# A change to a kernel

A Trainium2 kernel in raw Bass. Each change is traced through the code before it is run; then its result is given, and at the end why.

## The inputs

From the reference program:

~~~python
D_MODEL = 1024
BATCH = 1
SEQ = 512
DEPTH = 2
HEAD_DIM = 64
MLA_HEADS = 8
MLA_NOPE = 64
MLA_ROPE = 32
MLA_V = 64
MLA_Q_LORA = 384
MLA_KV_LORA = 256
ROPE_THETA = 10000.0
MOBA_HEADS = 8
MOBA_BLOCK = 256
MOBA_TOPK = 3
MOBA_QCHUNK = 32
SB_HEADS = 16
Q_BLOCK = 128
NUM_BUCKETS = 32
MAX_DISTANCE = 128
RMS_EPS = 1e-6
D_FF = -(-8 * D_MODEL // (3 * 256)) * 256
N_EVEN = (DEPTH + 1) // 2
N_ODD = DEPTH // 2
AB_IN = MLA_Q_LORA + MLA_KV_LORA + MLA_ROPE + 3 * MOBA_HEADS * HEAD_DIM
AB_OUT = MLA_HEADS * MLA_V + MOBA_HEADS * HEAD_DIM
SB_WIDTH = SB_HEADS * HEAD_DIM
kernel_name = 'hybrid_mla_moba_stickbreaking'
_drawn_inputs = setup_inputs
def setup_inputs(seed: int = 0) -> dict:
    key = jax.random.key(seed)
    ks = jax.random.split(key, 17)
    def nrm(k, shape, fan_in):
        return jax.random.normal(k, shape, jnp.float32) * (fan_in ** -0.5)
    def gain(k, shape):
        return 1.0 + 0.05 * jax.random.normal(k, shape, jnp.float32)
    return {
        'x': jax.random.normal(ks[0], (BATCH, SEQ, D_MODEL), jnp.float32),
        'mix_pre_g': gain(ks[1], (DEPTH, D_MODEL)),
        'mix_post_g': gain(ks[2], (DEPTH, D_MODEL)),
        'ffn_pre_g': gain(ks[3], (DEPTH, D_MODEL)),
        'ffn_post_g': gain(ks[4], (DEPTH, D_MODEL)),
        'ab_w_in': nrm(ks[5], (N_EVEN, D_MODEL, AB_IN), D_MODEL),
        'mla_q_norm_g': gain(ks[6], (N_EVEN, MLA_Q_LORA)),
        'mla_w_uq': nrm(ks[7], (N_EVEN, MLA_Q_LORA, MLA_HEADS * (MLA_NOPE + MLA_ROPE)), MLA_Q_LORA),
        'mla_kv_norm_g': gain(ks[8], (N_EVEN, MLA_KV_LORA)),
        'mla_w_ukv': nrm(ks[9], (N_EVEN, MLA_KV_LORA, MLA_HEADS * (MLA_NOPE + MLA_V)), MLA_KV_LORA),
        'ab_w_out': nrm(ks[10], (N_EVEN, AB_OUT, D_MODEL), AB_OUT),
        'rel_bias': 0.5 * jax.random.normal(ks[11], (NUM_BUCKETS, MOBA_HEADS), jnp.float32),
        'sb_w_qkv': nrm(ks[12], (N_ODD, D_MODEL, 3 * SB_WIDTH), D_MODEL),
        'sb_w_out': nrm(ks[13], (N_ODD, SB_WIDTH, D_MODEL), SB_WIDTH),
        'ffn_w_gate_up': nrm(ks[14], (DEPTH, D_MODEL, 2 * D_FF), D_MODEL),
        'ffn_w_down': nrm(ks[15], (DEPTH, D_FF, D_MODEL), D_FF),
    }
def setup_inputs(seed=0):
    import zlib
    import numpy as np
    out = dict(_drawn_inputs(seed))
    spreads = {}
    factors = {}
    for name, (base, spread) in spreads.items():
        noise = np.random.default_rng([zlib.crc32(name.encode()), seed]).standard_normal(out[name].shape)
        drawn = base * np.exp(spread * noise) if base else spread * noise
        out[name] = jnp.asarray(drawn.astype(out[name].dtype))
    for name, factor in factors.items():
        out[name] = (out[name] * factor).astype(out[name].dtype)
    return out
~~~

## The kernel

This version passes the check below. Parts that the changes do not touch are left out, as marked.

~~~python
import math
from contextlib import ExitStack
import numpy as np
import concourse.bass as bass
from concourse import mybir
F32 = mybir.dt.float32
F32R = mybir.dt.float32r
BF16 = mybir.dt.bfloat16
ALU = mybir.AluOpType
ACT = mybir.ActivationFunctionType
P = 128
T = 512
TT = T // P
D = 1024
KD = D // P
# ... lines 16 to 19 left out
HD = 64
ROPE = 32
QL, KVL = 384, 256
KQ, KKV = QL // P, KVL // P
MLA_QH = HD + ROPE
MLA_SCALE = float(MLA_QH) ** -0.5
SCALE = float(HD) ** -0.5
# ... lines 27 to 33 left out
COL_AT = {0: 0, 1: 512, 3: 896, 2: 1024}
CW = 1280
NSLOT = 3
AHEAD = 2
# ... lines 38 to 41 left out
CH_GU0 = CH_OUT0 + KD
CH_DN0 = CH_GU0 + 2 * KF
CH_SB = CH_DN0 + 3 * KD
CH_OUT1 = CH_SB + 3 * SB_PAIRS
CH_GU1 = CH_OUT1 + KD
# ... lines 47 to 49 left out
G_MIX_PRE, G_MIX_POST, G_FFN_PRE, G_FFN_POST, G_Q, G_KV, G_ROWS = 0, 16, 32, 48, 64, 67, 69
def rope_tables():
    half = ROPE // 2
# ... lines 53 to 65 left out
class Chunk:
    def __init__(self, c0, i=0, per=0):
        assert per % NSLOT == 0
        self.c0, self.i, self.per = c0, i, per
        self.slot = c0 % NSLOT
        self.turn = c0 // NSLOT + i * (per // NSLOT)
        self.n = c0 + i * per
    def later(self, k):
        return Chunk(self.c0 + k, self.i, self.per)
# ... lines 75 to 86 left out
def bass_hybrid_two_layers(nc, x, mix_pre_g, mix_post_g, ffn_pre_g, ffn_post_g, ab_w_in,
# ... lines 88 to 96 left out
    for it in items:
        if it[0] not in ("mv", "bv"):
            split_order[it[:3]] = len(split_order)
    inner_order = {}
    for it in items:
# ... lines 102 to 113 left out
    with ctx:
        def sem(name):
            return ctx.enter_context(nc.semaphore(name))
        def sb(stack, name, shape, dt=F32):
            return stack.enter_context(nc.sbuf_tensor(name, shape, dt))
        hT = sb(ctx, "residual", [P, KD, T])
        uh = sb(ctx, "u_hi", [P, KD, T], F32R)
        with ExitStack() as s:
            F = sb(s, "block_out", [P, KD, T])
        ul = sb(ctx, "u_lo", [P, KD, T], F32R)
        raw = sb(ctx, "w_raw", [P, NSLOT, 1024])
        wh = sb(ctx, "w_hi", [P, NSLOT, 1024], F32R)
        wl = sb(ctx, "w_lo", [P, NSLOT, 1024], F32R)
        ident = sb(ctx, "ident", [P, P])
        ones = sb(ctx, "ones", [P, P])
# ... lines 129 to 133 left out
        gains = sb(ctx, "gains", [P, G_ROWS])
        r_pre = sb(ctx, "r_pre", [P, T])
        r_post = sb(ctx, "r_post", [P, T])
        acc = sb(ctx, "sq_sum", [P, T])
        sqt = sb(ctx, "sq_tile", [P, T])
        diag = sb(ctx, "diag", [P, TT, P])
        tf = sb(ctx, "tf", [P, 2, T])
        rms = sb(ctx, "rms", [P, TT])
        rinv = sb(ctx, "rinv", [P, TT])
        ssx = sb(ctx, "ssx", [P, TT])
        eps_t = sb(ctx, "eps", [P, 1])
        with ExitStack() as at0:
# ... lines 146 to 165 left out
            with ExitStack() as s:
# ... lines 167 to 173 left out
                r_q = sb(s, "r_q", [P, T])
                r_kv = sb(s, "r_kv", [P, T])
                rt = sb(s, "rope_tmp", [P, 2, T])
            with ExitStack() as s:
                oBh = sb(s, "oB_hi", [P, 4, T], F32R)
                oBl = sb(s, "oB_lo", [P, 4, T], F32R)
                bias = sb(s, "bias", [P, 2, T])
# ... lines 181 to 189 left out
        with ExitStack() as s:
# ... lines 191 to 193 left out
            sq = [sb(s, f"sb_{n}", [P, 2, T], F32R) for n in ("q_hi", "q_lo", "k_hi", "k_lo")]
            lsp = sb(s, "softplus", [P, CW])
            nsh = sb(s, "nsp_hi", [P, CW], F32R)
            nsl = sb(s, "nsp_lo", [P, CW], F32R)
# ... lines 198 to 203 stand in the diff
        def banks(b):
            return ps[:, b:b + 3, :].rearrange("p b n -> p (b n)")
        SC, PT, O_BANK, P_BANK = banks(0), banks(3), 6, 7
# ... lines 207 to 211 left out
        w_hi, w_lo, w_used = sem("w_hi_done"), sem("w_lo_done"), sem("w_used")
        consts_ready = sem("consts_ready")
        tri_ready = sem("tri_ready")
        tri_r_ready = sem("tri_rounded")
        x_in = [sem(f"x_in{n}") for n in range(TT)]
        gains_in, tables_in, bias_in_sbuf = sem("gains_in"), sem("tables_in"), sem("bias_tables_in")
        gains_tr, gains_ready = sem("gains_transposed"), sem("gains_ready")
# ... lines 219 to 224 stand in the diff
        in_scaled = sem("latent_scaled")
        lat_hi, lat_ready = sem("latent_hi"), sem("latent_ready")
        brow_mm, brow_sb, brow_out = sem("bias_rows_mm"), sem("bias_rows_sbuf"), sem("bias_rows_dram")
        bias_in = [sem(f"bias_in{n}") for n in range(2)]
        pj_mm, pj_read, pj_hi, pj_lo = sem("proj_product"), sem("proj_bank_read"), sem("proj_hi"), sem("proj_lo")
        rp_sw, rp_cos, rp_sin, rp_done = sem("rope_swapped"), sem("rope_cos"), sem("rope_sin"), sem("rope_done")
# ... lines 231 to 235 left out
        f_read = sem("f_read")
        res_t, res_h = sem("branch_scaled"), sem("residual_added")
        gu_read = sem("gate_up_read")
        silu_done, act_mul = sem("silu_done"), sem("hidden_done")
        hid_hi, hid_lo = sem("hidden_hi_done"), sem("hidden_lo_done")
        v0_ready, v1_ready = sem("v_pad_ready"), sem("v1_pad_ready")
        qj_mm, qj_read, qj_hi, qj_lo = sem("sb_product"), sem("sb_bank_read"), sem("sb_hi"), sem("sb_lo")
        z_done, z_min, z_exp, z_ln = sem("z_done"), sem("z_clamped"), sem("z_exp"), sem("z_ln")
        ns_f, ns_hi, ns_lo = sem("softplus_ready"), sem("softplus_hi"), sem("softplus_lo")
# ... lines 245 to 250 stand in the diff
            stride = stride or cols
            dst = raw[:, c.slot, 0:kt * stride].rearrange("p (k n) -> p k n", k=kt)[:, :, 0:cols]
            sp.dma_start(dst, src.rearrange("(k p) n -> p k n", p=P)).then_inc(raw_in[c.slot], 16)
# ... lines 254 to 256 left out
        def width(c):
# ... lines 258 to 263 left out
        def split_hi(act, c, also=None):
            if c.c0 >= CH_END:
                return
            if also:
                act.wait_ge(*also)
            act.wait_ge(raw_in[c.slot], 16 * (c.turn + 1))
            if c.c0 >= NSLOT:
                act.wait_ge(w_used, c.n - NSLOT + 1)
            w = width(c.c0)
            act.activation(wh[:, c.slot, 0:w], raw[:, c.slot, 0:w], ACT.Copy).then_inc(w_hi, 1)
        def split_lo(dve, c):
            if c.c0 >= CH_END:
                return
            dve.wait_ge(w_hi, c.n + 1)
            w = width(c.c0)
            dve.tensor_tensor(wl[:, c.slot, 0:w], raw[:, c.slot, 0:w], wh[:, c.slot, 0:w].bitcast(F32),
                              ALU.subtract).then_inc(w_lo, 1)
        def mm3(o, lh, ll, rh, rl, start, stop):
            nc.tensor.matmul(o, lh, rh, start=start, stop=False, skip_group_check=True)
            nc.tensor.matmul(o, lh, rl, start=False, stop=False, skip_group_check=True)
            return nc.tensor.matmul(o, ll, rh, start=False, stop=stop, skip_group_check=True)
        def project(pe, o, c, kt, stride, at, m, xh, xl, first=0, total=None, x_ready=None):
            total = total or kt
            for k in range(kt):
                if x_ready:
                    pe.wait_ge(x_ready[0], x_ready[1] + k + 1)
                s = slice(k * stride + at, k * stride + at + m)
# ... lines 291 to 325 stand in the diff
                    act.wait_ge(st_sum, k - 1)
                act.activation(acc[:, :], src, ACT.Square).then_inc(sq_ready, 1)
            else:
                if AD0[k] + n > 1:
                    act.wait_ge(sq_added, AD0[k] + n - 1)
                act.activation(sqt[:, :], src, ACT.Square).then_inc(sq_ready, 1)
        def add_squares(pool, n, k):
            pool.wait_ge(sq_ready, SQ0[k] + n + 1)
# ... lines 334 to 344 stand in the diff
            at = 0
            total = sum(kt for _, kt in chunks)
            for c, kt in chunks:
                pe.wait_ge(w_lo, c.n + 1)
                for k in range(kt):
                    s = slice(k * P, (k + 1) * P)
                    xh, xl = operands(pe, at)
                    last = mm3(bank(b), wh[:, c.slot, s], wl[:, c.slot, s], xh, xl,
# ... lines 353 to 367 stand in the diff
                pass
            else:
                pool.wait_ge(sq_added, AD0[k] + n - 1)
            nc.gpsimd.tensor_tensor(acc[:, :], acc[:, :], sqt[:, :], ALU.add).then_inc(sq_added, 1)
        def out_sp(sp, ch, w):
            for n in range(KD):
                load(sp, Chunk(ch + n), w[:, n * P:(n + 1) * P], KD, P)
        OUT_BANK = (7, 0, 1, 2, 6, 7, 0, 1)
        def out_part(pe, ch, n, o_at, k0, k1):
# ... lines 377 to 379 left out
            for k in range(k0, k1):
                s = slice(k * P, (k + 1) * P)
                last = mm3(bank(OUT_BANK[n]), wh[:, c.slot, s], wl[:, c.slot, s], *o_at(k),
# ... lines 383 to 385 left out
        def out_pe(pe, ch, fn, o_at, o_ready, begun):
            pe.wait_ge(*o_ready)
            for n in range(KD):
                if n >= 5:
                    pe.wait_ge(f_read, fn * KD + n - 4)
                out_part(pe, ch, n, o_at, begun[n] if n < len(begun) else 0, KD)
        def out_act(act, ch, k):
# ... lines 393 to 438 stand in the diff
            def tile(n0, i):
                c = gu_chunk(ch, n0, i)
                for half in range(2):
                    at = half * FF + n0 * P
                    src = w[:, at:at + P] if isinstance(i, int) and i == 0 else w[:, bass.ds(i * (3 * P) + at, P)]
                    load(sp, c.later(half), src, KD, P)
            tile(0, 0)
            with sp.Fori(0, (KF - 1) // 3) as i:
# ... lines 447 to 469 stand in the diff
        def gu_act(act, ch, l, k):
            def hi(n0, i):
                act.wait_ge(act_mul, KF * l + n0 + i * 3 + 1)
                o = hidh[:, n0, :] if isinstance(i, int) else hidh[:, bass.ds(i * 3 + n0, 1), :]
# ... lines 474 to 487 stand in the diff
                    tile(b, i)
            hi(KF - 1, 0)
        def gu_pool(pool, l):
            def tile(n0, i):
                pool.wait_ge(silu_done, KF * l + n0 + i * 3 + 1)
                pool.wait_ge(gu_read, 2 * KF * l + 2 * n0 + i * 6 + 2)
                nc.gpsimd.tensor_tensor(us[:, n0 % 3, :], us[:, n0 % 3, :], gs[:, n0 % 3, :], ALU.mult)\
                    .then_inc(act_mul, 1)
# ... lines 496 to 499 left out
        def gu_dve(dve, ch, l, k):
            def lo(n0, i):
                dve.wait_ge(hid_hi, KF * l + n0 + i * 3 + 1)
                o = hidl[:, n0, :] if isinstance(i, int) else hidl[:, bass.ds(i * 3 + n0, 1), :]
                h = hidh[:, n0, :] if isinstance(i, int) else hidh[:, bass.ds(i * 3 + n0, 1), :]
# ... lines 505 to 523 stand in the diff
                    tile(b, i)
            lo(KF - 1, 0)
        def dn_chunks(ch, n0, i=0):
            return [(Chunk(ch + 3 * n0 + j, i, 6), kt) for j, (_, kt) in enumerate(DN_PARTS)]
        DN_TURNS = (KD - 2) // 2
        def dn_sp(sp, ch, w):
            def tile(n0, i):
                for (c, kt), (k0, _) in zip(dn_chunks(ch, n0, i), DN_PARTS):
                    rows = w[k0 * P:(k0 + kt) * P, :]
                    src = rows[:, n0 * P:(n0 + 1) * P] if isinstance(i, int) else rows[:, bass.ds(i * (2 * P) + n0 * P, P)]
                    load(sp, c, src, kt, P)
# ... lines 535 to 546 left out
            def tile(n0, i, first=False):
                f_pe(pe, dn_chunks(ch, n0, i), fn, n0 + i * 2, operands(first), 1, 6 + n0 % 2)
# ... lines 549 to 553 left out
            tile(KD - 2, 0)
            tile(KD - 1, 0)
# ... lines 556 to 564 stand in the diff
                tile(0, i)
                tile(1, i)
            tile(KD - 2, 0)
            tile(KD - 1, 0)
# ... lines 569 to 576 stand in the diff
            tile(KD - 2, 0)
# ... lines 578 to 581 left out
        lat_norm = [(N_CQ, 0), (N_CQ, 1), (N_CQ, 2), (N_CKV, 0), (N_CKV, 1)]
# ... lines 583 to 634 left out
        for n, it in enumerate(items):
# ... lines 636 to 639 left out
        for it in items:
# ... lines 641 to 743 left out
        for it in items:
# ... lines 745 to 822 left out
        def values(out_bank, v, buf, e, xh, xl, at0):
            for j in range(TT):
                w, at, cols = T - P * j, COL_AT[j] + at0, slice(HD * e, HD * e + P)
                mm = mm3(out_bank[:, P * j:T], v[0][:, buf, j, cols], v[1][:, buf, j, cols],
# ... lines 827 to 838 left out
        def o_act(act, p):
            act.wait_ge(pv_done, 2 * p + 2)
            act.activation(oh[p], bank(O_BANK), ACT.Copy).then_inc(o_hi, 1)
        def o_dve(dve, p):
# ... lines 843 to 856 stand in the diff
                    mm = nc.tensor.transpose(bank(P_BANK)[:, t * P:(t + 1) * P], tf[:, tb, t * P:(t + 1) * P],
                                             ident[:, :])
                mm.then_inc(qj_mm, 1)
        def tf_sb(par, j):
            return (par * 3 + j) % 2
# ... lines 862 to 869 left out
        def sb_split_act(act, p, j):
            split_hi(act, sb_later(p, j, AHEAD))
        def sb_split_dve(dve, p, j):
            split_lo(dve, sb_later(p, j, AHEAD))
        def sb_item_act(act, p, par, j):
            if j == 3:
                act.wait_ge(qj_mm, p + 1)
                if not isinstance(p, int) or p >= 2:
                    act.wait_ge(sv_done, 2 * p - 2)
                elif p == 0:
                    act.wait_ge(v1_ready, 1)
                src = bank(P_BANK).rearrange("p (t h n) -> p t h n", t=TT, h=2)
                a, b = v_views(sv[0], par)
                act.activation(a, src[:, :, 0, :], ACT.Copy)
                act.activation(b, src[:, :, 1, :], ACT.Copy).then_inc(qj_hi, 1)
                return
            act.wait_ge(qj_read, p * 4 + j + 1)
            if not isinstance(p, int) or p >= 2:
                act.wait_ge(z_done, 2 * p - 2)
            act.activation(sq[2 * j][:, par, :], tf[:, tf_sb(par, j), :], ACT.Copy).then_inc(qj_hi, 1)
        def sb_scale(dve, p, par, j):
# ... lines 891 to 897 stand in the diff
                dve.wait_ge(qj_hi, p * 3 + j + 1)
                nc.vector.tensor_tensor(sq[2 * j + 1][:, par, :], tf[:, tf_sb(par, j), :],
                                        sq[2 * j][:, par, :].bitcast(F32), ALU.subtract).then_inc(qj_lo, 1)
                return
            dve.wait_ge(qj_hi, p * 3 + 3)
            src = bank(P_BANK).rearrange("p (t h n) -> p t h n", t=TT, h=2)
            for x in range(2):
                ins = nc.vector.tensor_tensor(v_views(sv[1], par)[x], src[:, :, x, :],
                                              v_views(sv[0], par)[x].bitcast(F32), ALU.subtract)
            ins.then_inc(qj_read, 1)
        def z_pe(pe, p, par, e, first=False):
# ... lines 909 to 913 left out
            Z = ZB[e]
# ... lines 915 to 928 left out
        def z_dve_clamp(dve, p, e):
            dve.wait_ge(z_exp, p * 2 + e + 1)
            nc.vector.tensor_scalar(lsp[:, :], lsp[:, :], 1e17, None, ALU.min).then_inc(z_min, 1)
# ... lines 932 to 939 left out
        def ns_dve_hi(dve, p, e, first=False):
# ... lines 941 to 948 left out
        def c_pe(pe, p, e):
            hh = p * 2 + e
            pe.wait_ge(ns_lo, hh + 1)
            Z = ZB[e]
# ... lines 953 to 960 left out
        def w_act(act, p, e, first=False):
# ... lines 962 to 966 left out
        def w_dve(dve, p, e, first=False):
# ... lines 968 to 995 left out
        def sb_pair_pe(pe, p, par, first=False, last=False):
# ... lines 997 to 1020 left out
        def sb_pair_act(act, p, par, first=False, last=False):
# ... lines 1022 to 1041 left out
        def sb_pair_dve(dve, p, par, first=False, last=False):
# ... lines 1043 to 1126 left out
        def _(pool):
# ... lines 1128 to 1163 left out
            for hh in range(NH0):
# ... lines 1165 to 1168 left out
                    load_bias(1)
                elif 2 * MLA_PAIRS - 3 < hh < NH0 - 4:
# ... lines 1171 to 1192 stand in the diff
            for n in range(AHEAD):
                split_hi(act, Chunk(n))
            for k in range(KD):
                act.wait_ge(h_ready, k + 1)
                act.activation(uh[:, k, :], hT[:, k, :], ACT.Copy, scale=gains[:, k:k + 1]).then_inc(uh_ready, 1)
                if k % 2:
                    t = k // 2
                    act.wait_ge(x_in[t], 16)
                    if t:
                        act.wait_ge(ssx_ready, t)
                    act.activation(junk[:, :], xt[:, t, :], ACT.Square, accum_out=ssx[:, t:t + 1]).then_inc(ssx_ready, 1)
            act.wait_ge(consts_ready, 2)
            act.activation(negtri[:, :], tri_f[:, :], ACT.Copy, scale=-1.0)
# ... lines 1206 to 1212 stand in the diff
                    break
                hi, _, m = lat_dst[n]
# ... lines 1215 to 1218 left out
                act.activation(hi[:, m, :], tf[:, n % 2, :], ACT.Copy,
                               scale=gains[:, lat_gain[n]:lat_gain[n] + 1]).then_inc(lat_hi, 1)
                square(act, tf[:, n % 2, :], first, k)
            act.wait_ge(rp_done, 1)
# ... lines 1223 to 1230 stand in the diff
                    exp_act(act, 0)
                if n == 3:
# ... lines 1233 to 1235 left out
            for hh in range(NH0):
# ... lines 1237 to 1244 left out
                if hh == NH0 - 2:
                    split_hi(act, Chunk(CH_OUT0 + AHEAD))
                if hh + 2 < NH0:
                    exp_act(act, hh + 2)
                item_act(act, b)
                item_act(act, c)
# ... lines 1251 to 1281 stand in the diff
        @block.vector
        def _(dve):
            dve.wait_ge(gains_tr, 1)
            nc.vector.tensor_copy(gains[:, :], bank(7)[:, 0:G_ROWS]).then_inc(gains_ready, 1)
            dve.wait_ge(gains_ready, 1)
            for k in range(KD + 1):
# ... lines 1288 to 1290 left out
                if k:
                    m = k - 1
                    dve.wait_ge(uh_ready, m + 1)
                    nc.vector.scalar_tensor_tensor(ul[:, m, :], hT[:, m, :], gains[:, m:m + 1],
                                                   uh[:, m, :].bitcast(F32), ALU.mult, ALU.subtract)\
                        .then_inc(u_ready, 1)
                if k == 2:
                    for n in range(AHEAD):
                        split_lo(dve, Chunk(n))
            split_lo(dve, Chunk(AHEAD))
# ... lines 1301 to 1307 stand in the diff
                    split_lo(dve, Chunk(CH_IN + n + AHEAD))
                dve.wait_ge(w_used, CH_IN + n + 1)
                rows = slice(0, P) if n < 5 else ROPE_ROWS
# ... lines 1311 to 1316 left out
                if n < 5:
                    hi, lo, m = lat_dst[n]
                    dve.wait_ge(lat_hi, n + 1)
                    nc.vector.scalar_tensor_tensor(lo[:, m, :], tf[:, n % 2, :],
                                                   gains[:, lat_gain[n]:lat_gain[n] + 1],
                                                   hi[:, m, :].bitcast(F32), ALU.mult, ALU.subtract)\
# ... lines 1323 to 1325 left out
            dve.wait_ge(kr_hi, 1)
            for b in range(3):
# ... lines 1328 to 1335 stand in the diff
                item_lo(dve, it)
                if n == 2:
# ... lines 1338 to 1342 left out
            for hh in range(NH0):
# ... lines 1344 to 1360 left out
                item_lo(dve, c)
                if hh == NH0 - 2:
# ... lines 1363 to 1392 stand in the diff
            pe.wait_ge(gains_in, 16 * 6)
            nc.tensor.transpose(bank(7)[:, 0:G_ROWS], graw[:, :], ident[0:G_ROWS, 0:G_ROWS]).then_inc(gains_tr, 1)
            for k in range(KD):
                if k == KD - 1:
                    pe.wait_ge(gains_ready, 1)
                for t in range(TT):
                    if k == 0:
                        pe.wait_ge(x_in[t], 16)
                    mm = nc.tensor.transpose(bank(k)[:, t * P:(t + 1) * P], xt[:, t, k * P:(k + 1) * P], ident[:, :])
                mm.then_inc(x_tr, 1)
            for n, (_, cols) in enumerate(IN_TILES):
                c = Chunk(CH_IN + n)
                pe.wait_ge(w_lo, c.n + 1)
                project(pe, bank(n)[0:cols, :], c, KD, P, 0, cols, uh, ul,
                        x_ready=(u_ready, 0) if n == 0 else None).then_inc(w_used, 1)
                if n == 0:
                    pe.wait_ge(bias_in_sbuf, 32)
# ... lines 1410 to 1424 stand in the diff
                if n == 2:
# ... lines 1426 to 1428 left out
            for hh in range(NH0):
# ... lines 1430 to 1441 left out
                elif hh == NH0 - 1:
                    out_part(pe, CH_OUT0, 2, out0_at, 0, 6)
                pv_pe(pe, hh)
                item_pe(pe, c)
            pe.wait_ge(o_lo, NH0 // 2 - 1)
# ... lines 1447 to 1477 stand in the diff
                for t in range(TT):
                    mm = nc.tensor.transpose(bank(n)[:, t * P:(t + 1) * P], hT[:, n, t * P:(t + 1) * P], ident[:, :])
                mm.then_inc(y_tr, 1)
# ... lines 1481 to 1501 left out
~~~

## The check

Each version is built for the chip and then run in the instruction-level simulator with its race detector on. The run must end, and the outputs must be finite and agree with the reference within bounds. A version can fail by a data race, a semaphore race, a deadlock, NaN or inf, wrong values, a read of memory that it has not written, or a refusal by the build. The simulator fills memory that was never written with NaN and refuses most reads of bytes that still belong to an earlier tile.

## Change 1, to the kernel above

~~~diff
--- before.py
+++ after.py
@@ -198,6 +198,7 @@
             wf = sb(s, "stick", [P, CW])
             swh = sb(s, "stick_hi", [P, 2, CW], F32R)
             swl = sb(s, "stick_lo", [P, 2, CW], F32R)
+        root = diag[:, :, :].rearrange("p t n -> p (t n)")
         ps = ctx.enter_context(nc.psum_tensor("banks", [P, 8, T], F32))
         def bank(b):
             return ps[:, b, :]
@@ -219,6 +220,7 @@
         x_tr, h_ready = sem("x_transposed"), sem("h_copied")
         uh_ready, u_ready = sem("u_hi_ready"), sem("u_ready")
         ssx_ready = sem("x_square_sums")
+        sq_last = sem("last_squares")
         st_sum, st_rms, st_rinv = sem("stat_sums"), sem("stat_rms"), sem("stat_rinv")
         st_diag, st_bc, st_r = sem("stat_diag"), sem("stat_spread"), sem("stat_r_ready")
         sq_ready, sq_added = sem("squares_ready"), sem("squares_added")
@@ -245,6 +247,10 @@
         c_done, w_exp, sw_hi, sw_lo = sem("stick_sums"), sem("stick_exp"), sem("stick_hi"), sem("stick_lo")
         sv_done, so_hi_s, so_lo_s = sem("sb_pv_done"), sem("sb_o_hi"), sem("sb_o_lo")
         y_tr, y_sb, y_out = sem("y_transposed"), sem("y_sbuf"), sem("y_out")
+        EXP_SET, SQRT_SET, EXP_LN_SET, SILU_SET = 0, 3, 6, 18
+        def load_functions(act, n):
+            act.add_instruction(mybir.InstLoadActFuncSet(name=nc.get_next_instruction_name(), act_func_set_id=n,
+                                                         engine=mybir.EngineType.Activation))
         def load(sp, c, src, kt, cols, stride=None):
             if c.c0 >= NSLOT:
                 sp.wait_ge(w_lo, c.n - NSLOT + 1)
@@ -291,35 +297,35 @@
                 last = mm3(o, wh[:, c.slot, s], wl[:, c.slot, s], xh[:, first + k, :], xl[:, first + k, :],
                            start=(first + k == 0), stop=(first + k == total - 1))
             return last
-        def stat_pe(pe, k, b, adds=None):
-            if adds is not None:
-                pe.wait_ge(sq_added, adds)
-                for t in range(TT):
-                    last = nc.tensor.matmul(bank(b)[:, t:t + 1], acc[:, t * P:(t + 1) * P], ones[:, 0:1],
-                                            start=True, stop=True)
-                last.then_inc(st_sum, 1)
-        def stat_pe_spread(pe, k, b):
-            pe.wait_ge(st_diag, k + 1)
-            nc.tensor.matmul(bank(b), ones[:, :], diag[:, :, :].rearrange("p t n -> p (t n)"),
-                             start=True, stop=True).then_inc(st_bc, 1)
-        def stat_act(act, k, src, width):
-            if src is None:
-                act.wait_ge(ssx_ready, TT)
-                src = ssx[:, :]
-            else:
-                act.wait_ge(st_sum, k)
-            act.activation(rms[:, :], src, ACT.Sqrt, bias=eps_t[:, 0:1], scale=1.0 / width).then_inc(st_rms, 1)
-        def stat_dve(dve, k, b, dst):
+        def stat_pe(pe, k, b, adds, last=None):
+            pe.wait_ge(sq_added, adds)
+            mm = nc.tensor.matmul(bank(b), ones[:, :], acc[:, :], start=True, stop=last is None)
+            if last is not None:
+                pe.wait_ge(sq_last, last)
+                mm = nc.tensor.matmul(bank(b), ones[:, :], sqt[:, :], start=False, stop=True)
+            mm.then_inc(st_sum, 1)
+        def stat_act(act, k, b, width):
+            act.wait_ge(st_sum, k)
+            act.wait_ge(st_r, k)
+            act.activation(root, bank(b), ACT.Sqrt, bias=eps_t[:, 0:1], scale=1.0 / width).then_inc(st_rms, 1)
+        def stat_dve(dve, k, dst):
             dve.wait_ge(st_rms, k + 1)
+            nc.vector.reciprocal(dst[:, :], root).then_inc(st_r, 1)
+        def x_stat_act(act):
+            act.wait_ge(ssx_ready, TT)
+            act.activation(rms[:, :], ssx[:, :], ACT.Sqrt, bias=eps_t[:, 0:1], scale=1.0 / D).then_inc(st_rms, 1)
+        def x_stat_dve(dve, b, dst):
+            dve.wait_ge(st_rms, 1)
             nc.vector.reciprocal(rinv[:, :], rms[:, :]).then_inc(st_rinv, 1)
-            dve.wait_ge(st_rinv, k + 1)
-            if k:
-                dve.wait_ge(st_bc, k)
+            dve.wait_ge(st_rinv, 1)
             for t in range(TT):
                 last = nc.vector.tensor_scalar(diag[:, t, :], ident[:, :], rinv[:, t:t + 1], None, ALU.mult)
             last.then_inc(st_diag, 1)
-            dve.wait_ge(st_bc, k + 1)
+            dve.wait_ge(st_bc, 1)
             nc.vector.tensor_copy(dst[:, :], bank(b)).then_inc(st_r, 1)
+        def x_stat_pe(pe, b):
+            pe.wait_ge(st_diag, 1)
+            nc.tensor.matmul(bank(b), ones[:, :], root, start=True, stop=True).then_inc(st_bc, 1)
         def square(act, src, n, k):
             if n == 0:
                 if k > 1:
@@ -334,11 +340,25 @@
             if n > 1:
                 pool.wait_ge(sq_added, AD0[k] + n - 1)
             nc.gpsimd.tensor_tensor(acc[:, :], acc[:, :], sqt[:, :], ALU.add).then_inc(sq_added, 1)
+        def square_h(act, n, k):
+            if n == 0:
+                act.wait_ge(st_sum, k - 1)
+                dst = acc[:, :]
+            else:
+                if n > 2:
+                    act.wait_ge(sq_added, AD0[k] + n - 2)
+                dst = tf[:, n % 2, :]
+            act.activation(dst, hT[:, n, :], ACT.Square).then_inc(sq_ready, 1)
+        def add_h_squares(dve, n, k):
+            dve.wait_ge(sq_ready, SQ0[k] + n + 1)
+            if n > 1:
+                dve.wait_ge(sq_added, AD0[k] + n - 1)
+            nc.vector.tensor_tensor(acc[:, :], acc[:, :], tf[:, n % 2, :], ALU.add).then_inc(sq_added, 1)
         N_X, N_CQ, N_CKV, N_POST_A0, N_FFN0, N_POST_F0, N_SB, N_POST_A1, N_FFN1, N_POST_F1 = range(10)
         tiles_of = [0, KQ, KKV] + [KD] * 7
         posts = (N_POST_A0, N_POST_F0, N_POST_A1, N_POST_F1)
         SQ0 = [sum(t for j, t in enumerate(tiles_of[:k]) if j not in posts) for k in range(10)]
-        AD0 = [sum(t - 1 for t in tiles_of[1:k]) for k in range(11)]
+        AD0 = [sum(t - (2 if j in posts else 1) for j, t in enumerate(tiles_of[:k]) if j) for k in range(11)]
         def f_pe(pe, chunks, fn, n, operands, f0, b):
             if not (f0 == 0 and n is not None and isinstance(n, int) and n < 2):
                 pe.wait_ge(f_read, fn * KD + n - 1)
@@ -353,15 +373,18 @@
                                start=(at == 0), stop=(at == total - 1))
                     at += 1
                 last.then_inc(w_used, 1)
-        def f_act(act, last_chunk, b, n, first, k):
+        def f_act(act, last_chunk, b, n, first, k, final=False):
             act.wait_ge(w_used, last_chunk.n + 1)
-            act.activation(F[:, n, :] if isinstance(n, int) else F[:, bass.ds(n, 1), :], bank(b), ACT.Copy)
             if first:
                 act.wait_ge(st_sum, k - 1)
-                act.activation(acc[:, :], bank(b), ACT.Square).then_inc(f_read, 1)
+                act.activation(acc[:, :], bank(b), ACT.Square)
             else:
                 act.wait_ge(sq_added, AD0[k] + n - 1)
-                act.activation(sqt[:, :], bank(b), ACT.Square).then_inc(f_read, 1)
+                sq = act.activation(sqt[:, :], bank(b), ACT.Square)
+                if final:
+                    sq.then_inc(sq_last, 1)
+            act.activation(F[:, n, :] if isinstance(n, int) else F[:, bass.ds(n, 1), :], bank(b), ACT.Copy)\
+                .then_inc(f_read, 1)
         def f_pool(pool, fn, n, k):
             pool.wait_ge(f_read, fn * KD + n + 1)
             if isinstance(n, int) and n == 1:
@@ -393,46 +416,70 @@
             for n in range(KD):
                 if n:
                     split_hi(act, Chunk(ch + n + AHEAD))
-                f_act(act, Chunk(ch + n), OUT_BANK[n], n, n == 0, k)
+                if n == KD - 1:
+                    load_functions(act, SQRT_SET)
+                f_act(act, Chunk(ch + n), OUT_BANK[n], n, n == 0, k, n == KD - 1)
         def out_dve(dve, ch):
             for n in range(1, KD):
                 split_lo(dve, Chunk(ch + n + AHEAD))
         def f_adds(pool, fn, k):
-            for n in range(1, KD):
+            for n in range(1, KD - 1):
                 f_pool(pool, fn, n, k)
-        def res_sp(sp):
-            pass
-        def res_dve_branch(dve, r, n, g_post):
-            if n >= 2:
-                dve.wait_ge(res_h, KD * r + n - 1)
-            nc.vector.scalar_tensor_tensor(tf[:, n % 2, :], F[:, n, :], gains[:, g_post + n:g_post + n + 1],
-                                           r_post[:, :], ALU.mult, ALU.mult).then_inc(res_t, 1)
-        def res_dve(dve, r, k, g_post, g_pre):
-            stat_dve(dve, k, 0, r_post)
+        def res_dve(dve, r, k, g_post, g_pre, c):
+            stat_dve(dve, k, r_post)
             dve.wait_ge(st_r, k + 1)
             for n in range(KD + 1):
                 if n < KD:
-                    res_dve_branch(dve, r, n, g_post)
-                if n and g_pre is not None:
+                    if n >= 2:
+                        dve.wait_ge(res_h, KD * r + n - 1)
+                    if n == KD - 1:
+                        dve.wait_ge(f_read, KD * (r + 1))
+                    nc.vector.scalar_tensor_tensor(tf[:, n % 2, :], F[:, n, :], gains[:, g_post + n:g_post + n + 1],
+                                                   r_post[:, :], ALU.mult, ALU.mult).then_inc(res_t, 1)
+                if n == 0:
+                    dve.wait_ge(res_t, KD * r + 1)
+                    nc.vector.tensor_tensor(hT[:, 0, :], hT[:, 0, :], tf[:, 0, :], ALU.add).then_inc(res_h, 1)
+                elif g_pre is not None:
                     m = n - 1
                     dve.wait_ge(uh_ready, KD * (r + 1) + m + 1)
                     nc.vector.scalar_tensor_tensor(ul[:, m, :], hT[:, m, :], gains[:, g_pre + m:g_pre + m + 1],
                                                    uh[:, m, :].bitcast(F32), ALU.mult, ALU.subtract)\
                         .then_inc(u_ready, 1)
-        def res_act(act, r, k, g_pre):
+            if g_pre is None:
+                return
+            for n in range(1, KD):
+                add_h_squares(dve, n, k + 1)
+                if n == 3:
+                    split_lo(dve, Chunk(c + 3))
+            split_lo(dve, Chunk(c + 4))
+        def res_act(act, r, k, g_pre, c):
+            split_hi(act, Chunk(c + 2))
             for n in range(KD):
                 act.wait_ge(res_h, KD * r + n + 1)
                 act.activation(uh[:, n, :], hT[:, n, :], ACT.Copy, scale=gains[:, g_pre + n:g_pre + n + 1])\
                     .then_inc(uh_ready, 1)
-                square(act, hT[:, n, :], n, k + 1)
-        def res_pool(pool, r, k, more):
             for n in range(KD):
+                square_h(act, n, k + 1)
+                if n == 3:
+                    split_hi(act, Chunk(c + 3))
+            split_hi(act, Chunk(c + 4))
+        def res_pool(pool, r, c):
+            if c is not None:
+                split_lo(pool, Chunk(c + 2))
+            for n in range(1, KD):
                 pool.wait_ge(res_t, KD * r + n + 1)
                 nc.gpsimd.tensor_tensor(hT[:, n, :], hT[:, n, :], tf[:, n % 2, :], ALU.add).then_inc(res_h, 1)
-                if more and n > 1:
-                    add_squares(pool, n - 1, k + 1)
-            if more:
-                add_squares(pool, KD - 1, k + 1)
+        def two_products(pe, c, b0, b1, x_ready):
+            for n in range(2):
+                pe.wait_ge(w_lo, c.n + n + 1)
+            for k in range(KD):
+                pe.wait_ge(u_ready, x_ready + k + 1)
+                s = slice(k * P, (k + 1) * P)
+                for cc, b in ((c, b0), (c.later(1), b1)):
+                    mm = mm3(bank(b), wh[:, cc.slot, s], wl[:, cc.slot, s], uh[:, k, :], ul[:, k, :],
+                             start=(k == 0), stop=(k == KD - 1))
+                    if k == KD - 1:
+                        mm.then_inc(w_used, 1)
         def gu_chunk(ch, n0, i=0):
             return Chunk(ch + 2 * n0, i, 6)
         def gu_sp(sp, ch, w):
@@ -447,23 +494,21 @@
                 for b in range(1, 4):
                     tile(b, i)
         def gu_pe(pe, ch, l, k):
-            def tile(n0, i, k_outer=False):
+            def tile(n0, i):
                 c, b = gu_chunk(ch, n0, i), 2 * (n0 % 3)
                 for half in range(2):
                     cc = c.later(half)
                     pe.wait_ge(w_lo, cc.n + 1)
-                    if n0 or not isinstance(i, int):
-                        if n0 == 3 or not isinstance(i, int):
-                            pe.wait_ge(gu_read, base_wait(l, n0, i, half))
-                    project(pe, bank(b + half), cc, KD, P, 0, P, uh, ul,
-                            x_ready=(u_ready, KD * (2 * l + 1)) if n0 == 0 else None).then_inc(w_used, 1)
+                    if n0 == 3 or not isinstance(i, int):
+                        pe.wait_ge(gu_read, base_wait(l, n0, i, half))
+                    project(pe, bank(b + half), cc, KD, P, 0, P, uh, ul).then_inc(w_used, 1)
             def base_wait(l, n0, i, half):
                 return 2 * KF * l + 2 * (n0 - 3) + half + 1 + i * 6
-            tile(0, 0)
+            two_products(pe, gu_chunk(ch, 0), 0, 1, KD * (2 * l + 1))
+            tile(1, 0)
             stat_pe(pe, k, 6, AD0[k + 1])
-            stat_pe_spread(pe, k, 6)
-            for n0 in (1, 2, 3):
-                tile(n0, 0)
+            tile(2, 0)
+            tile(3, 0)
             with pe.Fori(1, (KF - 1) // 3) as i:
                 for b in range(1, 4):
                     tile(b, i)
@@ -474,14 +519,15 @@
                 act.activation(o, us[:, n0 % 3, :], ACT.Copy).then_inc(hid_hi, 1)
             def tile(n0, i, first=False):
                 c = gu_chunk(ch, n0, i)
-                split_hi(act, c.later(AHEAD))
-                split_hi(act, c.later(AHEAD + 1))
                 if first:
-                    stat_act(act, k, bank(6)[:, 0:TT], D)
-                else:
-                    hi(n0 - 1, i)
+                    stat_act(act, k, 6, D)
+                    load_functions(act, SILU_SET)
                 act.wait_ge(gu_read, 2 * KF * l + 2 * n0 + i * 6 + 1)
                 act.activation(gs[:, n0 % 3, :], gs[:, n0 % 3, :], ACT.Silu).then_inc(silu_done, 1)
+                if not first:
+                    split_hi(act, c.later(3))
+                    hi(n0 - 1, i)
+                    split_hi(act, c.later(4))
             tile(0, 0, True)
             with act.Fori(0, (KF - 1) // 3) as i:
                 for b in range(1, 4):
@@ -505,19 +551,18 @@
                 nc.vector.tensor_tensor(o, us[:, n0 % 3, :], h.bitcast(F32), ALU.subtract).then_inc(hid_lo, 1)
             def tile(n0, i, first=False):
                 c, b = gu_chunk(ch, n0, i), n0 % 3
-                split_lo(dve, c.later(AHEAD))
                 if first:
-                    split_lo(dve, c.later(AHEAD + 1))
-                    stat_dve(dve, k, 6, r_pre)
+                    stat_dve(dve, k, r_pre)
                     dve.wait_ge(st_r, k + 1)
                 dve.wait_ge(w_used, c.n + 1)
                 nc.vector.tensor_tensor(gs[:, b, :], bank(2 * b), r_pre[:, :], ALU.mult).then_inc(gu_read, 1)
                 if not first:
-                    split_lo(dve, c.later(AHEAD + 1))
+                    split_lo(dve, c.later(3))
                 dve.wait_ge(w_used, c.n + 2)
                 nc.vector.tensor_tensor(us[:, b, :], bank(2 * b + 1), r_pre[:, :], ALU.mult).then_inc(gu_read, 1)
                 if not first:
                     lo(n0 - 1, i)
+                    split_lo(dve, c.later(4))
             tile(0, 0, True)
             with dve.Fori(0, (KF - 1) // 3) as i:
                 for b in range(1, 4):
@@ -556,9 +601,14 @@
         def dn_act(act, ch, k):
             def tile(n0, i, first=False):
                 c = Chunk(ch + 3 * n0, i, 6)
-                for j in range(3):
-                    split_hi(act, c.later(AHEAD + j))
-                f_act(act, c.later(2), 6 + n0 % 2, n0 + i * 2, first, k)
+                final = n0 == KD - 1
+                split_hi(act, c.later(3))
+                split_hi(act, c.later(4))
+                if final:
+                    load_functions(act, SQRT_SET)
+                f_act(act, c.later(2), 6 + n0 % 2, n0 + i * 2, first, k, final)
+                if not final:
+                    split_hi(act, c.later(5))
             tile(0, 0, True)
             tile(1, 0)
             with act.Fori(1, DN_TURNS) as i:
@@ -569,8 +619,8 @@
         def dn_dve(dve, ch):
             def tile(n0, i):
                 c = Chunk(ch + 3 * n0, i, 6)
-                for j in range(3):
-                    split_lo(dve, c.later(AHEAD + j))
+                for j in range(3 if n0 < KD - 1 else 2):
+                    split_lo(dve, c.later(3 + j))
             with dve.Fori(0, DN_TURNS) as i:
                 tile(0, i)
                 tile(1, i)
@@ -843,14 +893,13 @@
             dve.wait_ge(o_hi, p + 1)
             nc.vector.tensor_tensor(ol[p], bank(O_BANK), oh[p].bitcast(F32), ALU.subtract).then_inc(o_lo, 1)
         def sb_item_pe(pe, p, par, j):
-            first = isinstance(p, int) and p == 0 and j == 0
-            if not first:
+            if not (isinstance(p, int) and p == 0 and j < 3):
                 pe.wait_ge(qj_read, p * 4 + j)
             if j < 3:
                 c = sb_chunk(p, j)
                 pe.wait_ge(w_lo, c.n + 1)
-                x_ready = (u_ready, KD * 2) if first else None
-                project(pe, bank(P_BANK), c, KD, P, 0, P, uh, ul, x_ready=x_ready).then_inc(w_used, 1)
+                b = 5 if isinstance(p, int) and p == 0 else P_BANK
+                project(pe, bank(b), c, KD, P, 0, P, uh, ul).then_inc(w_used, 1)
             else:
                 tb = tf_sb(par, 2)
                 for t in range(TT):
@@ -891,7 +940,8 @@
             dve.wait_ge(w_used, sb_chunk(p, j).n + 1)
             if not (isinstance(p, int) and p == 0):
                 dve.wait_ge(qj_mm, p)
-            nc.vector.scalar_tensor_tensor(tf[:, tf_sb(par, j), :], bank(P_BANK), -SCALE if j == 0 else 1.0,
+            b = (6, 7, 5)[j] if isinstance(p, int) and p == 0 else P_BANK
+            nc.vector.scalar_tensor_tensor(tf[:, tf_sb(par, j), :], bank(b), -SCALE if j == 0 else 1.0,
                                            r_pre[:, :], ALU.mult, ALU.mult).then_inc(qj_read, 1)
         def sb_item_dve(dve, p, par, j):
             if j < 2:
@@ -1171,22 +1221,22 @@
                     load_bias(hh - 2 * MLA_PAIRS + 4)
             pool.wait_ge(rp_cos, 2 * MLA_PAIRS + 1)
             f_adds(pool, 0, N_POST_A0)
-            res_pool(pool, 0, N_POST_A0, True)
+            res_pool(pool, 0, CH_GU0)
             gu_pool(pool, 0)
             f_adds(pool, 1, N_POST_F0)
+            res_pool(pool, 1, CH_SB)
             for v in sv:
                 ins = nc.gpsimd.memset(v[:, :, :, HD:2 * HD].bitcast(F32), 0.0)
             ins.then_inc(v1_ready, 1)
-            res_pool(pool, 1, N_POST_F0, True)
             def pair(pool, p, par, first=False, last=False):
                 w_pool(pool, p, 0)
                 w_pool(pool, p, 1)
             sb_turns(pool, pair)
             f_adds(pool, 2, N_POST_A1)
-            res_pool(pool, 2, N_POST_A1, True)
+            res_pool(pool, 2, CH_GU1)
             gu_pool(pool, 1)
             f_adds(pool, 3, N_POST_F1)
-            res_pool(pool, 3, N_POST_F1, False)
+            res_pool(pool, 3, None)
         @block.scalar
         def _(act):
             act.wait_ge(gains_ready, 1)
@@ -1206,7 +1256,7 @@
             act.activation(negones[:, :], ones[:, :], ACT.Copy, scale=-1.0)
             act.activation(identb[:, :], ident[:, :], ACT.Copy)
             act.activation(big[:, :], tri_f[:, :], ACT.Copy, scale=-NEG).then_inc(tri_r_ready, 1)
-            stat_act(act, N_X, None, D)
+            x_stat_act(act)
             for n in range(len(IN_TILES)):
                 split_hi(act, Chunk(CH_IN + n + AHEAD), ukv(CH_IN + n + AHEAD))
                 if n == len(IN_TILES) - 1:
@@ -1223,8 +1273,9 @@
             for b in range(3):
                 ins = act.activation(mq[2][ROPE_ROWS, b, :], tf[ROPE_ROWS, 1, :], ACT.Copy)
             ins.then_inc(kr_hi, 1)
-            stat_act(act, N_CQ, bank(6)[:, 0:TT], QL)
-            stat_act(act, N_CKV, bank(6)[:, 0:TT], KVL)
+            stat_act(act, N_CQ, 6, QL)
+            stat_act(act, N_CKV, 6, KVL)
+            load_functions(act, EXP_SET)
             for n, it in enumerate(items[0:8]):
                 item_act(act, it)
                 if n == 2:
@@ -1251,31 +1302,27 @@
                 if hh % 2:
                     o_act(act, hh // 2)
             out_act(act, CH_OUT0, N_POST_A0)
-            stat_act(act, N_POST_A0, bank(0)[:, 0:TT], D)
-            res_act(act, 0, N_POST_A0, G_FFN_PRE)
+            stat_act(act, N_POST_A0, 0, D)
+            res_act(act, 0, N_POST_A0, G_FFN_PRE, CH_GU0)
             gu_act(act, CH_GU0, 0, N_FFN0)
             dn_act(act, CH_DN0, N_POST_F0)
-            stat_act(act, N_POST_F0, bank(0)[:, 0:TT], D)
-            res_act(act, 1, N_POST_F0, G_MIX_PRE + KD)
-            act.wait_ge(res_h, 2 * KD)
-            stat_act(act, N_SB, bank(0)[:, 0:TT], D)
-            for j in range(4):
-                if j < 3:
-                    sb_split_act(act, 0, j)
-                if j != 2:
-                    sb_item_act(act, 0, 0, j)
-            act.add_instruction(mybir.InstLoadActFuncSet(name=nc.get_next_instruction_name(), act_func_set_id=6,
-                                                         engine=mybir.EngineType.Activation))
+            stat_act(act, N_POST_F0, 0, D)
+            res_act(act, 1, N_POST_F0, G_MIX_PRE + KD, CH_SB)
+            stat_act(act, N_SB, 0, D)
+            load_functions(act, EXP_LN_SET)
+            sb_item_act(act, 0, 0, 0)
+            sb_item_act(act, 0, 0, 1)
             z_act_exp(act, 0, 0)
+            sb_item_act(act, 0, 0, 3)
             z_act_ln(act, 0, 0)
             sb_turns(act, sb_pair_act)
             sb_o_act(act, SB_PAIRS - 1)
             out_act(act, CH_OUT1, N_POST_A1)
-            stat_act(act, N_POST_A1, bank(0)[:, 0:TT], D)
-            res_act(act, 2, N_POST_A1, G_FFN_PRE + KD)
+            stat_act(act, N_POST_A1, 0, D)
+            res_act(act, 2, N_POST_A1, G_FFN_PRE + KD, CH_GU1)
             gu_act(act, CH_GU1, 1, N_FFN1)
             dn_act(act, CH_DN1, N_POST_F1)
-            stat_act(act, N_POST_F1, bank(0)[:, 0:TT], D)
+            stat_act(act, N_POST_F1, 0, D)
             for n in range(KD):
                 act.wait_ge(y_tr, n + 1)
                 act.activation(ot[:, n, :], bank(n), ACT.Copy).then_inc(y_sb, 1)
@@ -1301,7 +1348,7 @@
             dve.wait_ge(brow_mm, 1)
             nc.vector.tensor_copy(brow[:, 0:T], bank(6)[0:8, :])
             nc.vector.tensor_copy(brow[:, T:640], bank(7)[0:8, 0:640 - T]).then_inc(brow_sb, 1)
-            stat_dve(dve, N_X, 5, r_pre)
+            x_stat_dve(dve, 5, r_pre)
             dve.wait_ge(st_r, 1)
             for n in range(len(IN_TILES)):
                 if n:
@@ -1328,8 +1375,8 @@
                 ins = nc.vector.tensor_tensor(mq[3][ROPE_ROWS, b, :], tf[ROPE_ROWS, 1, :],
                                               mq[2][ROPE_ROWS, b, :].bitcast(F32), ALU.subtract)
             ins.then_inc(kr_lo, 1)
-            stat_dve(dve, N_CQ, 6, r_q)
-            stat_dve(dve, N_CKV, 6, r_kv)
+            stat_dve(dve, N_CQ, r_q)
+            stat_dve(dve, N_CKV, r_kv)
             dve.wait_ge(st_r, 3)
             for n, it in enumerate(items[0:8]):
                 item_scale(dve, it)
@@ -1363,30 +1410,30 @@
                     split_lo(dve, Chunk(CH_OUT0 + AHEAD))
             o_dve(dve, NH0 // 2 - 1)
             out_dve(dve, CH_OUT0)
-            res_dve(dve, 0, N_POST_A0, G_MIX_POST, G_FFN_PRE)
+            res_dve(dve, 0, N_POST_A0, G_MIX_POST, G_FFN_PRE, CH_GU0)
             gu_dve(dve, CH_GU0, 0, N_FFN0)
             dn_dve(dve, CH_DN0)
-            res_dve(dve, 1, N_POST_F0, G_FFN_POST, G_MIX_PRE + KD)
-            for j in range(3):
-                sb_split_dve(dve, 0, j)
-                if j == 0:
-                    stat_dve(dve, N_SB, 0, r_pre)
-                    dve.wait_ge(st_r, N_SB + 1)
-                sb_scale(dve, 0, 0, j)
-                if j < 2:
-                    sb_item_dve(dve, 0, 0, j)
+            res_dve(dve, 1, N_POST_F0, G_FFN_POST, G_MIX_PRE + KD, CH_SB)
+            stat_dve(dve, N_SB, r_pre)
+            dve.wait_ge(st_r, N_SB + 1)
+            sb_scale(dve, 0, 0, 0)
+            sb_scale(dve, 0, 0, 1)
+            sb_item_dve(dve, 0, 0, 0)
+            sb_item_dve(dve, 0, 0, 1)
+            dve.wait_ge(qj_lo, 1)
+            sb_scale(dve, 0, 0, 2)
+            z_dve_clamp(dve, 0, 0)
             sb_item_dve(dve, 0, 0, 3)
-            z_dve_clamp(dve, 0, 0)
             z_dve(dve, 0, 0)
             ns_dve_hi(dve, 0, 0, True)
             ns_dve_lo(dve, 0, 0)
             sb_turns(dve, sb_pair_dve)
             sb_o_dve(dve, SB_PAIRS - 1)
             out_dve(dve, CH_OUT1)
-            res_dve(dve, 2, N_POST_A1, G_MIX_POST + KD, G_FFN_PRE + KD)
+            res_dve(dve, 2, N_POST_A1, G_MIX_POST + KD, G_FFN_PRE + KD, CH_GU1)
             gu_dve(dve, CH_GU1, 1, N_FFN1)
             dn_dve(dve, CH_DN1)
-            res_dve(dve, 3, N_POST_F1, G_FFN_POST + KD, None)
+            res_dve(dve, 3, N_POST_F1, G_FFN_POST + KD, None, None)
         @block.tensor
         def _(pe):
             pe.wait_ge(consts_ready, 1)
@@ -1410,15 +1457,13 @@
                     nc.tensor.matmul(bank(6)[0:8, :], rb[:, :], hot[:, 0:T], start=True, stop=True)
                     nc.tensor.matmul(bank(7)[0:8, 0:640 - T], rb[:, :], hot[:, T:640], start=True, stop=True)\
                         .then_inc(brow_mm, 1)
-                    stat_pe_spread(pe, N_X, 5)
+                    x_stat_pe(pe, 5)
                 if n == 4:
                     pe.wait_ge(brow_sb, 1)
                     pe.wait_ge(st_r, 1)
                     stat_pe(pe, N_CQ, 6, AD0[N_CKV])
-            stat_pe_spread(pe, N_CQ, 6)
-            pe.wait_ge(st_r, N_CQ + 1)
+            pe.wait_ge(st_rms, N_CQ + 1)
             stat_pe(pe, N_CKV, 6, AD0[N_CKV + 1])
-            stat_pe_spread(pe, N_CKV, 6)
             pe.wait_ge(lat_ready, 5)
             for n, it in enumerate(items[0:8]):
                 item_pe(pe, it)
@@ -1447,31 +1492,27 @@
             for n in range(3):
                 out_part(pe, CH_OUT0, n, out0_at, 6, 7)
             out_pe(pe, CH_OUT0, 0, out0_at, (o_lo, MLA_PAIRS + MOBA_PAIRS), (7, 7, 7))
-            stat_pe(pe, N_POST_A0, 0, AD0[N_POST_A0 + 1])
-            stat_pe_spread(pe, N_POST_A0, 0)
+            stat_pe(pe, N_POST_A0, 0, AD0[N_POST_A0 + 1], 1)
             gu_pe(pe, CH_GU0, 0, N_FFN0)
             dn_pe(pe, CH_DN0, 1, 0)
-            stat_pe(pe, N_POST_F0, 0, AD0[N_POST_F0 + 1])
-            stat_pe_spread(pe, N_POST_F0, 0)
+            stat_pe(pe, N_POST_F0, 0, AD0[N_POST_F0 + 1], 2)
             pe.wait_ge(tri_r_ready, 1)
-            sb_item_pe(pe, 0, 0, 0)
+            two_products(pe, Chunk(CH_SB), 6, 7, 2 * KD)
+            sb_item_pe(pe, 0, 0, 2)
             stat_pe(pe, N_SB, 0, AD0[N_SB + 1])
-            stat_pe_spread(pe, N_SB, 0)
-            for j in range(1, 4):
-                sb_item_pe(pe, 0, 0, j)
+            pe.wait_ge(st_rms, N_SB + 1)
             z_pe(pe, 0, 0, 0)
+            sb_item_pe(pe, 0, 0, 3)
             sb_turns(pe, sb_pair_pe)
             sb_pv_pe(pe, SB_PAIRS - 1, 1, 1)
             pe.wait_ge(so_lo_s, SB_PAIRS - 1)
             for n in range(3):
                 out_part(pe, CH_OUT1, n, out1_at, 6, 7)
             out_pe(pe, CH_OUT1, 2, out1_at, (so_lo_s, SB_PAIRS), (7, 7, 7))
-            stat_pe(pe, N_POST_A1, 0, AD0[N_POST_A1 + 1])
-            stat_pe_spread(pe, N_POST_A1, 0)
+            stat_pe(pe, N_POST_A1, 0, AD0[N_POST_A1 + 1], 3)
             gu_pe(pe, CH_GU1, 1, N_FFN1)
             dn_pe(pe, CH_DN1, 3, 1)
-            stat_pe(pe, N_POST_F1, 0, AD0[N_POST_F1 + 1])
-            stat_pe_spread(pe, N_POST_F1, 0)
+            stat_pe(pe, N_POST_F1, 0, AD0[N_POST_F1 + 1], 4)
             pe.wait_ge(st_r, N_POST_F1 + 1)
             for n in range(KD):
                 pe.wait_ge(res_h, 3 * KD + n + 1)
~~~

### Trace

1. Hunks in order.
 - `root`: flat [P, 512] view of `diag`.
 - New semaphore `sq_last`, and `load_functions` with set ids 0, 3, 6, 18.
 - Statistics: `stat_pe` now multiplies `ones` by `acc` (and `sqt` for posts) into a whole bank. `stat_act` writes `root`; `stat_dve` takes its reciprocal. The old scheme stays as `x_stat_*`.
 - `square_h` and `add_h_squares` use `tf` and run on ACT and DVE.
 - `AD0` gives 6 adds per post. `f_act` squares first, then copies to `F`. `f_adds` stops at n=6.
 - `res_*`: DVE adds tile 0 and Pool adds tiles 1..7. The splits of chunks c+2, c+3, c+4 move here, with `split_lo(pool, Chunk(c + 2))` on the Pool side.
 - `two_products`: two chunks, banks 0/1 or 6/7.
 - `gu_*` and `dn_*`: splits shifted to distances 3, 4, 5.
 - Stick-breaking pair 0: banks 6, 7, 5. The engine bodies are updated to match.

2. Statistics shapes. `acc` is [128,512] F32 and `ones` is [128,128], so the output is [128,512], which is one 2 KiB bank. `start=True, stop=False` on `acc` and then `start=False` on `sqt` accumulates in one bank, with no PE write between. ACT reads PSUM and writes SBUF, and the reciprocal is SBUF to SBUF. All of these operands are legal.

3. Can `root` be overwritten too early? `st_r` is 1 after x and k+1 after statistic k. ACT for k=1 waits `st_r` 1. The x copy followed `dve.wait_ge(st_bc, 1)`, so PE had finished with `diag`. For k=3 it waits 3, which is the reciprocal of k=2. The line `act.wait_ge(st_r, k)` closes this.

4. Post adds. For k=3 the additions are n=1..6, so `AD0[4] = AD0[3] + 6`. ACT at n=7 waits `AD0[3]+6`, so `sqt` is free, and it increments `sq_last` to 1. PE waits 6 adds and then `sq_last` 1. Four posts give 1, 2, 3, 4, matching the calls. Bank 0 held out product n=6. The sixth add waits `f_read` 7, now attached to the `F` copy of that bank, so the bank is free before the statistic. ACT may still read bank 1, which is a different bank.

5. Residual, r=0. DVE writes `tf[0]`, waits `res_t` 1 and adds tile 0 (`res_h` 1). It then writes `tf[1]` (`res_t` 2), and Pool adds tile 1 (`res_h` 2). Pool cannot increment before DVE, because `res_t` 2 comes from a later DVE instruction. At n=2, `res_h` 1 frees `tf[0]`; at n=7, `res_h` 6 frees `tf[1]`. `square_h` n=1 writes `tf[1]` only after ACT's first loop waited `res_h` 8. Tile n=3 waits add n=1. These reuses hold.

6. `two_products` for the gate: PE waits `u_ready` first. DVE reaches that after `uh_ready`, which ACT gives after both the `F` copy from bank 1 and the square root from bank 0. Both banks are free.

7. The moved split. Its body is unchanged: `dve.wait_ge(w_hi, c.n + 1)`, then `nc.vector.tensor_tensor(wl[...], ...).then_inc(w_lo, 1)`. Called as `split_lo(pool, Chunk(c + 2))`, the wait goes to the Pool queue, yet the subtraction is named for Vector. It is emitted while the body `def _(pool)` is traced, not the body under `@block.vector`. What does Vector then execute? Every other compute operation in the Pool body is written `nc.gpsimd`. The Vector body holds no split of c+2 in `res_dve`: it has only `Chunk(c + 3)` and `Chunk(c + 4)`. If each engine runs only its own body, the subtraction never runs and `w_lo` loses one count. Neither the printed lines nor the Trainium skill say how the builder places such an instruction.

8. Counts under that reading, c = `CH_GU0`. `out_dve` splits up to `CH_OUT0+9` = c+1, so `w_lo` = c+2, and `two_products` (needs c+1, c+2) passes. DVE's split of c+3 makes `w_lo` c+3, and PE takes chunk c+2 on a wrong increment. The split of c+4 makes c+4. In the loops the splits run ahead, so the missing count stays hidden for a while. The wait for the down tiles is met the same way, one split further ahead.

9. Next phase, c = `CH_SB`. The last down tile splits `c.later(3)` and `c.later(4)`, which are `CH_SB` and `CH_SB+1`. A full count would be c+2, but the actual count is c+1. `two_products` waits `w_lo` ≥ c+2. The next possible increment is DVE's `split_lo(dve, Chunk(c + 3))`, which waits `w_hi` c+4. ACT's `split_hi(Chunk(c + 3))` waits `w_used` ≥ c+1, that is, chunk c used by PE. PE uses chunk c only after the wait just named. PE waits on DVE, DVE on ACT and ACT on PE: a closed cycle.

10. Suppose instead that the subtraction did run on Pool. Pool waits `w_hi` c+3. ACT's `split_hi(c+2)` waits `w_used` ≥ c, and its load waits `w_lo` ≥ c. Neither requires DVE's split of c+1. `stat_act` needs `st_sum` and an older `st_r`, so it does not order that split either. The `w_lo` increments for c+1 and c+2 would be unordered and could meet each other's waits, which is a semaphore race. Suppose it landed in Vector's queue at the point of tracing: it would run without its wait. No reading of this call is clean.

11. Remaining places. For pair 0, q goes to bank 6, k to bank 7 and v to bank 5. Bank 6 and bank 7 last held down products, read by ACT before `u_ready`. The transpose for j=3 waits `qj_read` 3, which follows scale 2. The `z_pe` bank reuse is guarded by `st_rms` for bank 0, while `ZB` and its other waits are left out. `sb_scale` 2 writes `tf[0]` after `qj_lo` 1, so item 0 is finished with it.

12. Weighing. The statistics, residual and bank changes hold. The Pool-side split with a Vector instruction is the fault. The most direct reading leaves `w_lo` short and ends in the cycle of step 9. A semaphore race or a refusal by the builder are the alternatives. The forecast is a hang.

Verdict before the run: it deadlocks (chance of passing: 6 in 100).

### Result

The version failed with a semaphore race.

~~~text
SemaphoreRace: Pool (I-571) increments semaphore 106:w_lo_done from 36 to 37 and is not ordered after SP (I-8077)'s wait for it >= 35, which can be met by DVE (I-2865) (incremented it to 35) and also by this update: on hardware the wait may pass after either.
~~~

## Trying a fix

Step 10's first reading found this fault. Pool's I-571 is `split_lo(pool, Chunk(c + 2))` with c = `CH_GU0`, raising `w_lo` from 36 to 37; DVE's I-2865 made 35. SP's wait for 35 guards a load. Pool needs its own wait for DVE's 36.

~~~diff
--- before.py
+++ after.py
@@ -466,4 +466,5 @@
         def res_pool(pool, r, c):
             if c is not None:
+                pool.wait_ge(w_lo, c + 2)
                 split_lo(pool, Chunk(c + 2))
             for n in range(1, KD):
~~~

The wait puts Pool's increment after DVE's split of c+1, so after every increment the SP wait counted, at all three residuals. DVE's split of c+3 already follows Pool's through `res_h` and `uh_ready`. The splits of c and c+1 need nothing from `res_pool`, so no cycle forms. The main risk is a hidden fault in the stick-breaking bank order, whose `z_pe` lines are partly left out. Chance of passing: 81 in 100.

The patched version passed the check.

The run confirms that a Pool wait for DVE's split of c+1 suffices; the patched version was not run on a chip. The patch cures the fault: all the printed increments of `w_lo` now have one order, and the subtraction stays on Pool. It gives up the overlap of Pool's split with DVE's splits of c and c+1. "Pool needs its own wait" is too strict: the split could also go to DVE's queue, after `out_dve` or, at `CH_SB`, after `dn_dve`. No run tested the other hunks alone.

## Why change 1 failed

The rule behind the message: an increment that a wait did not count, but that could meet it early, has to follow that wait or the increments it counted. Before the change the printed calls gave every split to DVE, whose one strict FIFO queue ordered the counts. With Pool as a second producer, SP could overwrite `raw` before DVE reads it. On a chip the early load is possible if DVE lags, since the engines are unsynchronized; that corruption was not run.

The trace in hindsight. Step 7 went wrong. It quoted the body as `nc.vector.tensor_tensor(wl[...], ...)` and called it unchanged, but the printed helper says `dve.tensor_tensor(wl[:, c.slot, 0:w], ...`, on the parameter. Passing `pool` moves both the wait and the subtraction to Pool, so the builder's placement was never in question.

Step 8's missing count and its "wrong increment" from that loss fall with it. So does step 9's cycle: `w_lo` at `CH_SB` reaches c+2 as needed.

Step 10 had the right event, with correct waits (`w_used` ≥ c, load `w_lo` ≥ c) and unordered increments for c+1 and c+2. It was treated as a side case and not followed to SP's load. It also missed that chunk c's split is equally unordered. Its third case, a subtraction on Vector without its wait, cannot arise. Step 12 repeated the Vector instruction, which does not exist, and ranked the hang first. The patched version kept the call on Pool and passed, so the missing order was the fault, not the choice of engine.

To carry over. When a helper that increments a counting semaphore is called with another engine, read whether its instruction uses the parameter or a fixed `nc` engine. Then check, for each wait that an increment of either producer could meet early, that the increment is ordered after that wait or after the increments that the wait counts. Include the waits that guard buffer reuse.
